# A change to a kernel

A Trainium2 kernel in raw Bass. Each change is traced through the code before it is run; then its result is given, and at the end why.

## The inputs

From the reference program:

~~~python
D_MODEL = 1024
BATCH = 1
SEQ = 512
DEPTH = 2
DEC_BATCH = 8
DEC_SEQ = 4
PAST_LEN = 2048
PAGE_SIZE = 128
HEAD_DIM = 64
N_Q_HEADS = 12
N_KV_HEADS = 4
GQA_GROUP = N_Q_HEADS // N_KV_HEADS
WINDOW = 128
Q_BLOCK = WINDOW
ROPE_THETA = 10000.0
CONV_CH = N_Q_HEADS * HEAD_DIM
CONV_W = 3
N_MEM = 256
N_X_HEADS = 4
X_DIM = N_X_HEADS * HEAD_DIM
D_FF = 4 * D_MODEL
N_MIXERS = 2
N_ATT_LAYERS = (DEPTH + 1) // 2
N_CONV_LAYERS = DEPTH // 2
ATT_IN = N_Q_HEADS * HEAD_DIM + 2 * N_KV_HEADS * HEAD_DIM + X_DIM
CONV_IN = 3 * CONV_CH + X_DIM
MIX_OUT = CONV_CH + X_DIM
EPS = 1e-6
NEG = -1e30
kernel_name = "hybrid_swa_sink_shortconv_memxattn_step"
_drawn_inputs = setup_inputs
def setup_inputs(seed: int = 0) -> dict:
    key = jax.random.key(seed)
    ks = jax.random.split(key, 24)
    f32 = jnp.float32
    def nrm(k, shape, scale=1.0):
        return jax.random.normal(k, shape, f32) * scale
    def gain(k, shape):
        return 1.0 + 0.05 * jax.random.normal(k, shape, f32)
    return {
        "x_prompt": nrm(ks[0], (BATCH, SEQ, D_MODEL)),
        "x_sample": nrm(ks[1], (DEC_BATCH, DEC_SEQ, D_MODEL)),
        "mem_prompt": nrm(ks[2], (BATCH, N_MEM, D_MODEL)),
        "cache_swa_k": nrm(ks[3], (N_ATT_LAYERS, DEC_BATCH, WINDOW, N_KV_HEADS, HEAD_DIM)),
        "cache_swa_v": nrm(ks[4], (N_ATT_LAYERS, DEC_BATCH, WINDOW, N_KV_HEADS, HEAD_DIM)),
        "state_conv": nrm(ks[5], (N_CONV_LAYERS, DEC_BATCH, CONV_W - 1, CONV_CH)),
        "cache_mem_k": nrm(ks[6], (DEPTH, DEC_BATCH, N_MEM, N_X_HEADS, HEAD_DIM)),
        "cache_mem_v": nrm(ks[7], (DEPTH, DEC_BATCH, N_MEM, N_X_HEADS, HEAD_DIM)),
        "norm_mix": gain(ks[8], (DEPTH, D_MODEL)),
        "w_in_att": nrm(ks[9], (N_ATT_LAYERS, D_MODEL, ATT_IN), D_MODEL ** -0.5),
        "q_norm_att": gain(ks[10], (N_ATT_LAYERS, HEAD_DIM)),
        "k_norm_att": gain(ks[11], (N_ATT_LAYERS, HEAD_DIM)),
        "sinks": nrm(ks[12], (N_ATT_LAYERS, N_Q_HEADS), 0.5),
        "w_in_conv": nrm(ks[13], (N_CONV_LAYERS, D_MODEL, CONV_IN), D_MODEL ** -0.5),
        "conv_w": nrm(ks[14], (N_CONV_LAYERS, CONV_W, CONV_CH), CONV_W ** -0.5),
        "norm_mem": gain(ks[15], (DEPTH, D_MODEL)),
        "w_mem_kv": nrm(ks[16], (DEPTH, D_MODEL, 2 * X_DIM), D_MODEL ** -0.5),
        "q_norm_x": gain(ks[17], (DEPTH, HEAD_DIM)),
        "k_norm_x": gain(ks[18], (DEPTH, HEAD_DIM)),
        "w_out": nrm(ks[19], (DEPTH, MIX_OUT, D_MODEL), MIX_OUT ** -0.5),
        "norm_mlp": gain(ks[20], (DEPTH, D_MODEL)),
        "w_up": nrm(ks[21], (DEPTH, D_MODEL, D_FF), D_MODEL ** -0.5),
        "w_down": nrm(ks[22], (DEPTH, D_FF, D_MODEL), D_FF ** -0.5),
    }
def setup_inputs(seed=0):
    import zlib
    import numpy as np
    out = dict(_drawn_inputs(seed))
    spreads = {}
    factors = {'q_norm_att': 5.609, 'sinks': 8.0, 'q_norm_x': 8.0}
    for name, (base, spread) in spreads.items():
        noise = np.random.default_rng([zlib.crc32(name.encode()), seed]).standard_normal(out[name].shape)
        drawn = base * np.exp(spread * noise) if base else spread * noise
        out[name] = __import__('jax').numpy.asarray(drawn.astype(out[name].dtype))
    for name, factor in factors.items():
        out[name] = (out[name] * factor).astype(out[name].dtype)
    return out
~~~

## The kernel

This version passes the check below. Parts that the changes do not touch are left out, as marked.

~~~python
from contextlib import ExitStack
import numpy as np
import concourse.bass as bass
from concourse import mybir
D = 1024
SEQ = 512
SB, ST = 8, 4
NS = SB * ST
NT = SEQ + NS
HALF = NT // 2
KC = D // 128
NMEM = 256
HD = 64
NQH, NKV, NXH = 12, 4, 4
GRP = NQH // NKV
CONVC = NQH * HD // 128
# ... lines 17 to 19 left out
QROW = 32
PAST = 2048
EPS = 1e-6
NEG = -1e30
SCALE = HD ** -0.5
DUO = 256
# ... lines 26 to 46 left out
def build_kernel(nc, xT, memT, wst, cst, rope, swakT, swav, xkT, xv, yT, o_kp, o_vp, o_cp, o_mk, o_mv,
# ... lines 48 to 51 left out
    def place(name, shape, dt=f32, at=None):
        size = int(np.prod(shape[1:])) * 4
        where = base[0] if at is None else at
        if at is None:
            base[0] += (size + 31) // 32 * 32
            assert base[0] <= nc.sbuf_usable_end, (name, base[0], nc.sbuf_usable_end)
        return nc.alloc_sbuf_tensor_at(name, shape, dt, offset=where), where
    X, _ = place("x_res", [128, KC, NT])
    act_hl, at_act = [], []
    for i in range(2):
        hi, where = place(f"act{i}_hi", [128, KC, NT], f32r)
        lo, _ = place(f"act{i}_lo", [128, KC, NT], f32r)
        act_hl.append((hi, lo))
# ... lines 65 to 70 stand in the diff
    at_s = at_v + 2 * (SEQ + 8) * 4
    sconv, _ = place("sconv", [128, CONVC, SB, ST + 2], at=at_s)
    oconv, _ = place("oconv", [128, CONVC, NT], at=at_s + CONVC * SB * (ST + 2) * 4)
    qpad1, _ = place("qpad1", [128, 2, SB, QROW], at=at_s + CONVC * (SB * (ST + 2) + NT) * 4)
    Zs = [z0, z1]
    NORM_TO = [0, 1, 1, 0]
    stage, _ = place("w_stage", [128, 2, KC, DUO])
    w_hi, at_whi = place("w_hi", [128, 2, KC, DUO], f32r)
    w_lo, at_wlo = place("w_lo", [128, 2, KC, DUO], f32r)
    wf_hl = [place(f"wf{i}", [128, 8, KC // 2, 128], f32r, at=w)[0] for i, w in enumerate((at_whi, at_wlo))]
    rstd, at_rstd = place("rstd", [128, NT])
    ptx, _ = place("ptx", [128, 2, 256], at=at_rstd)
    psq, at_psq = place("psq", [128, NT])
    pacc, _ = place("pacc", [128, NT])
    msq, at_msq = place("msq", [128, KC, NMEM])
    wsum, _ = place("w_sum", [128, 4, KC // 2, 128], at=at_msq)
    sm0, _ = place("sm0", [128, 6, 260], at=at_psq)
    sm2, _ = place("sm2", [128, 6, 260], at=at_psq + 6 * 260 * 4)
    sm = [sm0, sm1, sm2]
    tmp, at_tmp = place("tmp", [128, 6, NT])
    qs, _ = place("qs", [128, 2, SB, QROW], at=at_tmp)
# ... lines 92 to 97 stand in the diff
    nsink, _ = place("nsink", [128, 16])
    memk, _ = place("memk", [128, 2, 2, NMEM])
    memv, _ = place("memv", [128, 2, 2, NXH * HD])
    vp, at_vp = place("vp", [128, 4, NKV * HD])
    vn, _ = place("vn", [128, NKV * HD])
    xrows = [place(f"xrows{l}", [128, 2, NXH * HD], at=at_tmp + b * NT * 4)[0] for l, b in enumerate((4, 1))]
    ocross, _ = place("ocross", [128, 2, NT], at=at_vp)
    kt, at_kt = place("kt", [128, 2, SB, 132])
    memx, _ = place("memx", [128, KC, NMEM], at=at_kt)
    vb, at_vb = place("vb", [128, SB, NKV * HD])
    at_x2 = (at_vp + 31) // 32 * 32
    XF_SIZE = (KC // 2) * HALF * 4
    xf_hl = [[place(f"xf{l}_{i}", [128, 4, KC // 2, HALF], f32r, at=at_act[1 - l] + i * KC * NT * 4)[0] for i in range(2)]
             for l in range(2)]
    xf2_hl = [place(f"xf2_{i}", [128, 3, KC // 2, HALF], f32r, at=at_x2 + 3 * XF_SIZE * i)[0] for i in range(2)]
    kxs = [place(f"kx{i}", [128, 2, 4, NMEM], at=w)[0] for i, w in enumerate((at_kt, at_vb))]
    vxs = [place(f"vx{i}", [128, 2, 4, NXH * HD], at=w)[0] for i, w in enumerate((at_kt, at_vb))]
    pt, at_pt = place("pt", [128, 2, 2, 768])
    cs, _ = place("cs", [128, 2, NT], at=at_pt)
    st, _ = place("st", [128, 3, 3, 6])
    mst, _ = place("mst", [128, 4])
    kst, _ = place("kst", [128, 2, 3, NXH])
    tails, _ = place("tails", [128, CONVC, 2])
    stails, _ = place("stails", [128, CONVC, SB, 2])
    with ExitStack() as ctx:
        def sem(name):
            return ctx.enter_context(nc.semaphore(name))
        zps = [ctx.enter_context(nc.psum_tensor(f"zps{i}", [128, 2, 512], f32)) for i in range(2)]
        tps = ctx.enter_context(nc.psum_tensor("tps", [128, 2, 512], f32))
        ops = ctx.enter_context(nc.psum_tensor("ops", [128, 2, 512], f32))
        w_in = [sem(f"w_in{d}") for d in range(2)]
        w_his = [sem(f"w_his{d}") for d in range(2)]
        w_his_part, w_los_part, w_his_half, w_los_half = (sem(s) for s in ("w_his_part", "w_los_part", "w_his_half", "w_los_half"))
        zeroed, one_rdy = sem("zeroed"), sem("one_rdy")
        w_los = [sem(f"w_los{d}") for d in range(2)]
        z_full = [sem(f"z_full{s}") for s in range(2)]
        z_free = [sem(f"z_free{s}") for s in range(2)]
        ld = {n: sem("ld_" + n) for n in ("con", "con2", "mem0", "mem1", "mem2", "mem3", "w0", "w1", "w2", "w3", "x", "x1", "rope", "kt", "vb", "kx0", "kx1", "vx0", "vx1")}
        m_hi, m_sq, m_los = sem("m_hi"), sem("m_sq"), [sem(f"m_lo{l}") for l in range(2)]
        k_sq, k_ms, k_sd, k_r, k_n, k_t, mk_out = (sem(s) for s in ("k_sq", "k_ms", "k_sd", "k_r", "k_n", "k_t", "mk_out"))
        x0_sq, x0_add = sem("x0_sq"), sem("x0_add")
        a_his, a_los = sem("a_his"), sem("a_los")
# ... lines 140 to 145 stand in the diff
        u_sq, u_hi, u_lo = sem("u_sq"), sem("u_hi"), sem("u_lo")
        w_sum12, w_sum34, w_sum1, w_sum2 = sem("w_sum12"), sem("w_sum34"), sem("w_sum1"), sem("w_sum2")
        w_hi_a11, w_hi_s12, w_hi_s34 = (sem("w_hi_" + s) for s in ("a11", "s12", "s34"))
        w_lo_a11, w_lo_s12, w_lo_s34 = (sem("w_lo_" + s) for s in ("a11", "s12", "s34"))
        x_raw, x_his, x_los = sem("x_raw"), sem("x_his"), sem("x_los")
        x_sq, x_add = sem("x_sq"), sem("x_add")
        prod = {i: sem(f"prod_{i}") for i in (1, 2, 5, 6, 7)}
        t1_out, u2_out, u5_out = sem("t1_out"), sem("u2_out"), sem("u5_out")
        c11_out, c12_out, c22_out, h2_out, u_relu = (sem(s) for s in ("c11_out", "c12_out", "c22_out", "h2_out", "u_relu"))
        y_mul, u_sq2 = sem("y_mul"), sem("u_sq2")
        g_s, g_max, g_exp, g_r, g_p, g_pv, g_t, g_pt, g_o, g_ohi, g_olo = (
            sem("g_" + s) for s in ("s", "max", "exp", "r", "p", "pv", "t", "pt", "o", "ohi", "olo"))
        qp_rdy, kt_new = sem("qp_rdy"), sem("kt_new")
        c_o, c_tail, c_read, c_hi, c_lo = (sem("c_" + s) for s in ("o", "tail", "read", "hi", "lo"))
# ... lines 160 to 165 stand in the diff
        eps = eps_t[:, 0:1]
        def gain(norm, k):
            return con[:, C_G + 8 * norm + k:C_G + 8 * norm + k + 1]
        def hgain(i, a=0, b=128):
            return con[a:b, C_HG + i:C_HG + i + 1]
        def tap(j, c):
            return con[:, C_CW + 6 * j + c:C_CW + 6 * j + c + 1]
        def halves(ap2d):
            return ap2d.rearrange("p (h t) -> p h t", h=2)
        def zp(slot, n=HALF):
# ... lines 176 to 196 left out
        def bank_b(n):
            return zps[n % 2][:, 0, 0:HALF]
        def bank_c(n):
            return zps[n % 2][:, 1, 0:HALF]
        def bank_a(n):
            return ops[:, n % 2, 0:HALF]
        def half_tmp(buf, i):
            return tmp[:, buf, i * HALF:(i + 1) * HALF]
# ... lines 205 to 212 left out
        NORMS = [("att", 0, i) for i in range(8)]
        N_QX = [len(NORMS), len(NORMS) + 2]
# ... lines 215 to 225 left out
        def key_raw(tb):
            return tmp[:, 4, tb * 256:(tb + 1) * 256]
        def key_sq(tb):
            return tmp[:, tb, 0:256]
        def key_normed(tb):
            return tmp[:, 5, tb * 256:(tb + 1) * 256]
# ... lines 232 to 245 left out
        def first_sink(j):
            kind, a, b = GR[j]
            return {"swa": 6 * b, "ss": NQH}.get(kind)
# ... lines 249 to 333 left out
        def _(sp):
            for i in range(4):
                c = slice(2 * i, 2 * i + 2)
                sp.dma_start(memx[:, c, :], memT[:, c, :]).then_inc(ld[f"mem{i}"], 16)
                sp.dma_start(stage[:, 0, c], wst[0, :, c]).then_inc(ld[f"w{i}"] if i < 3 else w_in[0], 16)
            for h in range(2):
                c = slice(4 * h, 4 * h + 4)
                sp.dma_start(stage[:, 1, c], wst[1, :, c]).then_inc(w_in[1] if h else ld["w3"], 16)
            def swapped(r):
# ... lines 343 to 345 left out
                for to in range(0, 128, 32):
                    sp.dma_start(tmp[to:to + 32, 4 + r % 2, :], z0[to ^ 32:(to ^ 32) + 32, r, :]).then_inc(r_sw[r % 2], 16)
# ... lines 348 to 364 left out
            sp.wait_ge(ld["vb"], 16)
# ... lines 366 to 387 left out
        def _(pe):
            tfree, ofree = [None], [None]
            def take(cell):
                if cell[0] is not None:
                    pe.wait_ge(*cell[0])
            def panel(q, p, hi, lo, c0=0, c1=NT, ready=None, order=range(KC), between=None):
# ... lines 394 to 399 left out
                for j, k in enumerate(order):
                    if ready is not None:
                        pe.wait_ge(*ready(j))
                    for i, (w_, r_) in enumerate(((w_hi, hi), (w_hi, lo), (w_lo, hi))):
                        for h in range(parts):
                            mm = pe.matmul(zps[slot][:, h, 0:n], w_[:, d, k, w:w + 128],
                                           r_[:, k, c0 + h * n:c0 + (h + 1) * n],
                                           start=(j == 0 and i == 0), stop=(j == KC - 1 and i == 2))
                    if j == KC - 1:
                        mm.then_inc(z_full[slot], 1)
                    if between is not None:
                        between(j, mm)
            def colsum(n, cols):
# ... lines 413 to 415 left out
                    pe.wait_ge(x0_add, KC - 1)
                else:
                    pe.wait_ge(sq_acc, 1)
                take(tfree)
                parts = 2 if cols > 512 else 1
                w = cols // parts
                for h in range(parts):
                    mm = pe.matmul(tps[:, h, 0:w], ones, pacc[:, h * w:(h + 1) * w], start=True, stop=True)
# ... lines 424 to 429 stand in the diff
                    mm = pe.matmul(tps[:, h, 0:HALF], headones, tmp[:, n % 2, h * HALF:(h + 1) * HALF], start=True, stop=True)
                mm.then_inc(n_ms, 1)
                tfree[0] = (n_dev, n + 1)
            def memory_products(l, p, k):
                d, tb = p // 2, p % 2
                c = l * NMEM + tb * 128
                for i, (w_, r_) in enumerate(((w_hi, 0), (w_hi, 1), (w_lo, 0))):
                    mm = pe.matmul(zps[tb][:, d, 0:256], act_hl[1][r_][:, k, c:c + 128], w_[:, d, k, :],
                                   start=(k == 0 and i == 0), stop=(k == KC - 1 and i == 2))
                if k == KC - 1:
                    mm.then_inc(z_full[tb], 1)
# ... lines 441 to 465 left out
            def memory_sums():
                pe.wait_ge(one_rdy, 1)
                pe.wait_ge(m_sq, KC)
                for tb in range(2):
                    for k in range(KC):
                        mm = pe.matmul(tps[:, tb, 0:1], msq[:, k, tb * 128:(tb + 1) * 128], one[:, :],
                                       start=(k == 0), stop=(k == KC - 1))
                mm.then_inc(s_full, 1)
                tfree[0] = (s_sd, 1)
            def turn_keys(m):
# ... lines 476 to 479 left out
                for c in range(2):
                    mm = pe.transpose(ops[:, tb, c * 128:(c + 1) * 128], key_normed(tb)[:, c * 128:(c + 1) * 128], ident)
                mm.then_inc(k_t, 1)
                ofree[0] = (mk_out, m + 1)
            def turn_v(c):
                taken(pe, Q_ATT + 2, 2 + c)
                take(ofree)
                for t in range(4):
                    pe.transpose(ops[:, 0, t * 128:(t + 1) * 128], z0[:, 10 + c, t * 128:(t + 1) * 128], ident)
                pe.transpose(ops[0:NS, 1, 0:128], z0[:, 10 + c, SEQ:NT], ident).then_inc(v_t, 1)
                ofree[0] = (v_out, 1 + c)
            def score_pair(j, p):
                kind, a, b = GR[j]
                n = PAIR0[j] + p - PAIR0[1]
                if j == 0 and p == 0:
                    take(ofree)
                    ofree[0] = (g_max, PAIR0[1])
# ... lines 497 to 500 left out
                if j >= G_L1 and p == 0:
                    take(tfree)
                if kind == "swa":
# ... lines 504 to 506 left out
                    for hf in range(2):
                        r = slice(64 * hf, 64 * hf + 64)
                        mm = pe.matmul(score_cols(j, p, hf), z0[r, 2 + b * 3 + p, a * 128:(a + 1) * 128],
                                       z0[r, b, max(a - 1, 0) * 128:(a + 1) * 128], start=True, stop=True)
                if kind == "xp":
                    pe.wait_ge(n_out, N_QX[a] + 2)
                    pe.wait_ge(mk_out, 4)
                    for hf in range(2):
                        r, t = slice(64 * hf, 64 * hf + 64), b % 2 * 2 + p
                        mm = pe.matmul(score_cols(j, p, hf), Zs[a][r, (8 if a == 0 else 0) + b // 2, t * 128:(t + 1) * 128],
                                       memk[r, a, b // 2, :], start=True, stop=True)
                if kind == "ss":
                    pe.wait_ge(kt_new, 2)
                    pe.wait_ge(qp_rdy, 1)
                    for hf in range(2):
                        for i in range(4):
                            mm = pe.matmul(score_cols(j, p, hf)[32 * i:32 * i + 32, :], qs[:, p, 4 * hf + i, :],
                                           kt[:, p, 4 * hf + i, :], start=True, stop=True)
                if kind == "sx":
                    pe.wait_ge(qp_rdy, 2 + a)
                    for hb in range(2):
                        pe.wait_ge(ld[f"kx{hb}"], 16 * (a + 1))
                        for hp in range(2):
                            for i in range(4):
                                mm = pe.matmul(score_cols(j, p, hb)[32 * i:32 * i + 32, :], (qpad0, qpad1)[a][:, hp, 4 * hb + i, :],
                                               kxs[hb][:, hp, i, :], start=(hp == 0), stop=(hp == 1))
                mm.then_inc(g_s, 1)
                if j >= G_L1:
                    tfree[0] = (g_max, PAIR0[j] + p + 1)
            def turn_pair(j, p):
# ... lines 537 to 548 left out
                bank = tps[:, n % 2]
                for i in range(2):
                    u = 2 * p + i
                    for t in range(width(j) // 128):
                        mm = pe.transpose(bank[:, t * 256 + i * 128:t * 256 + (i + 1) * 128], sm[slot(j)][:, u, t * 128:(t + 1) * 128], ident)
                    if GR[j][0] == "ss":
                        mm = pe.transpose(bank[0:NS, 256 + i * 128:256 + (i + 1) * 128], sm[slot(j)][:, u, 160:192], ident)
                mm.then_inc(g_t, 1)
                tfree[0] = (g_pt, n + 1)
            def values(j):
# ... lines 559 to 575 left out
                for i, t in enumerate(tiles):
                    for hf in range(2):
                        h = 2 * hp + hf
                        v = vp[:, t, h * 64:(h + 1) * 64] if kind == "swa" else memv[:, a, t, h * 64:(h + 1) * 64]
                        mm = pe.matmul(ops[64 * hf:64 * hf + 64, hp, half * 256:half * 256 + n], v,
# ... lines 581 to 587 left out
            def values_ss():
# ... lines 589 to 591 left out
                for hp in range(2):
                    for hb in range(2):
# ... lines 594 to 596 left out
                        for i in range(4):
                            at = c + QROW * i
                            mm = pe.matmul(ops[32 * i:32 * i + 32, 0, c:c + 128], pts[:, 0, at:at + QROW],
                                           vb[:, 4 * hb + i, hp * 128:(hp + 1) * 128], start=False, stop=True, skip_group_check=True)
                mm.then_inc(g_o, 1)
            def turn_sample_rows():
# ... lines 603 to 606 left out
                for hp in range(2):
                    for hb in range(2):
                        c = hp * 256 + hb * 128
                        mm = pe.transpose(ops[:, 1, c:c + 128], xrows[0][:, hp, hb * 128:(hb + 1) * 128], ident)
                mm.then_inc(g_o, 1)
            def values_sx(l):
# ... lines 613 to 617 left out
                for hb in range(2):
                    pe.wait_ge(ld[f"vx{hb}"], 16 * (l + 1))
                    for i in range(4):
                        s_ = 4 * hb + i
                        for t in range(2):
                            mm = pe.matmul(ops[32 * i:32 * i + 32, 1 - l, hb * 256:(hb + 1) * 256],
                                           probs[:, t, s_ * QROW:(s_ + 1) * QROW], vxs[hb][:, t, i, :], start=(t == 0), stop=(t == 1))
                mm.then_inc(g_o, 1)
            def turn_rows(l):
# ... lines 627 to 630 left out
                for hb in range(2):
                    for c in range(2):
                        mm = pe.transpose(ops[:, l, c * 256 + hb * 128:c * 256 + (hb + 1) * 128], xrows[l][:, hb, c * 128:(c + 1) * 128], ident)
                mm.then_inc(g_o, 1)
# ... lines 635 to 651 left out
            def panel_by_halves(q, p, hi, lo):
                d, slot, w = p // 2, p % 2, (p % 2) * 128
                pe.wait_ge(z_free[slot], q * 2 + p // 2)
                for h in range(2):
                    for k in range(KC):
                        for i, (w_, r_) in enumerate(((w_hi, hi), (w_hi, lo), (w_lo, hi))):
                            mm = pe.matmul(zps[slot][:, h, 0:HALF], w_[:, d, k, w:w + 128], r_[:, k, h * HALF:(h + 1) * HALF],
                                           start=(k == 0 and i == 0), stop=(k == KC - 1 and i == 2))
                    mm.then_inc((z_half, z_full[slot])[h], 1)
            def product(i, bank, l, begin, fresh, done, n=0):
                fw, fx = PRODUCTS[i]
                fw = fw[n % 2] if i == 1 else fw
                for a in range(KC // 2):
                    if fresh:
                        pe.wait_ge(x_los, 24 * l + 6 * a + X_STEP[i])
                    for j, (pw, px) in enumerate(((0, 0), (0, 1), (1, 0))):
                        mm = pe.matmul(bank, wf_hl[pw][:, fw, a, :], x_form(l, px, fx, a)[:, 0, :], start=(begin and a == 0 and j == 0),
                                       stop=(a == KC // 2 - 1 and j == 2), skip_group_check=True)
                mm.then_inc(done, 1)
# ... lines 671 to 739 left out
                memory_panel(l, p)
            pe.wait_ge(ld["con2"], 16)
            turn_keys(0)
            turn_keys(1)
            memory_panel(1, 3)
            for i in range(12):
                panel(Q_ATT + i // 4, i % 4, *act_hl[0], ready=normed(0) if i == 0 else None,
# ... lines 747 to 754 stand in the diff
                if i == 11:
                    turn_v(0)
            attention_0()
            out_proj(Q_OUT0, 0, lambda k: (g_olo, O0_READY[k]), range(KC))
            mlp(Q_MLP0, 0, 3)
            def chunk_read(k, mm):
                if k < EARLY:
                    mm.then_inc(c_read, 1)
            for i in range(20):
# ... lines 764 to 769 left out
                if i in (1, 2):
                    headsum(N_QX[1] + i - 1)
# ... lines 772 to 784 left out
        def _(dve):
# ... lines 786 to 790 left out
            def split_lo(q, d):
                dve.wait_ge(w_his[d], q + 1)
                dve.tensor_tensor(w_lo[:, d], stage[:, d], w_hi[:, d].bitcast(f32), ALU.subtract).then_inc(w_los[d], 1)
# ... lines 794 to 796 left out
            def lo_s12(u):
                dve.wait_ge(w_hi_s12, u + 1)
                dve.tensor_tensor(w_form(1, W_S1, 2), wsum[:, 0:2], w_form(0, W_S1, 2).bitcast(f32), ALU.subtract).then_inc(w_lo_s12, 1)
# ... lines 800 to 816 left out
            def lo_s34(u):
                dve.wait_ge(w_hi_s34, u + 1)
                dve.tensor_tensor(w_form(1, W_S3, 2), wsum[:, 2:4], w_form(0, W_S3, 2).bitcast(f32), ALU.subtract).then_inc(w_lo_s34, 1)
            def lo_a11(u, n):
                dve.wait_ge(w_hi_a11, u + 1)
                dve.tensor_tensor(w_form(1, W_A11[n % 2])[:, 0], w_block(n % 2, 0, 0), w_form(0, W_A11[n % 2])[:, 0].bitcast(f32),
                                  ALU.subtract).then_inc(w_lo_a11, 1)
            def lo_a12_a22(q, n):
# ... lines 825 to 827 left out
                dve.tensor_tensor(w_form(1, W_A12, 2), src, w_form(0, W_A12, 2).bitcast(f32), ALU.subtract).then_inc(w_los[d], 1)
            def take_scaled(q, p, out, cols=NT):
                full(dve, q, p)
                if cols > 512:
                    ins = dve.tensor_tensor(halves(out), zp(p % 2), halves(rstd[:, :]), ALU.mult)
                else:
                    ins = dve.tensor_tensor(out, zps[p % 2][:, 0, 0:cols], rstd[:, 0:cols], ALU.mult)
                ins.then_inc(z_free[p % 2], 1)
            def inv_rms(n, cols):
                dve.wait_ge(s_sd, n)
                dve.reciprocal(rstd[:, 0:cols], tmp[:, 2, 0:cols]).then_inc(s_rstd, 1)
                dve.wait_ge(s_rstd, n)
            def head_norm(n):
                kind, l, i = NORMS[n]
# ... lines 842 to 848 stand in the diff
                if n != N_QX[0] + 1:
                    head_norm_out(n)
            def head_norm_out(n):
# ... lines 852 to 857 stand in the diff
                dve.tensor_tensor(z, z, cs[:, 0, :], ALU.mult)
                link(dve.tensor_tensor(other, other, cs[:, 1, :], ALU.mult))
                dve.tensor_tensor(z, z, other, ALU.add).then_inc(r_last, 1)
            def key_sums(m):
                dve.wait_ge(k_sq, m + 1)
                dve.tensor_reduce(kst[:, m % 2, 0, :], by_head(key_sq(m % 2)), mybir.AxisListType.X, ALU.add).then_inc(k_ms, 1)
            def key_norm(m):
                dve.wait_ge(k_sd, m + 1)
# ... lines 866 to 869 left out
                dve.tensor_tensor(by_head(key_normed(m % 2)), by_head(key_raw(m % 2)),
                                  kst[:, m % 2, 2, :].unsqueeze(2).broadcast_to([128, NXH, HD]), ALU.mult).then_inc(k_n, 1)
# ... lines 872 to 876 left out
            def norm_lo(n, k, norm):
                dve.wait_ge(a_his, 4 * n + k + 1)
                hi, lo = act_hl[NORM_TO[n]]
                dve.scalar_tensor_tensor(out=lo[:, k, :], in0=X[:, k, :], scalar=gain(norm, k),
                                         in1=hi[:, k, :].bitcast(f32), op0=ALU.mult, op1=ALU.subtract).then_inc(a_los, 1)
            def residual(q, m):
# ... lines 883 to 885 left out
                dve.tensor_tensor(halves(X[:, m, :]), zp(p % 2), halves(X[:, m, :]), ALU.add).then_inc(z_free[p % 2], 1)
            def scaled_residual(q, m):
                p = m % 4
                full(dve, q + m // 4, p)
                dve.tensor_tensor(halves(tmp[:, 0, :]), zp(p % 2), halves(rstd[:, :]), ALU.mult).then_inc(y_mul, 1)
                return p
            def max_pair(j, p):
# ... lines 893 to 903 left out
                for hf in range(2):
# ... lines 905 to 912 left out
                    ins = dve.tensor_tensor_reduce(out=sm[b][:, u, 0:w], in0=score_cols(j, p, hf), in1=mask, scale=-SCALE, scalar=first,
# ... lines 914 to 919 left out
            def scale(j):
                at, w = slot(j), width(j)
                if any(scaled_by(j, u) == "dve" for u in range(2 * pairs(j))):
                    dve.wait_ge(g_r, j + 1)
                for u in range(2 * pairs(j)):
                    if scaled_by(j, u) == "dve":
                        dve.tensor_scalar(sm[at][:, u, 0:w], sm[at][:, u, 0:w], st[:, at, 2, u:u + 1], None, ALU.mult).then_inc(g_pv, 1)
            def product_lo(n):
# ... lines 928 to 931 left out
                for dst, src in product_parts(n):
                    ins = dve.tensor_tensor(dst(lo, 0), src, dst(hi, 0).bitcast(f32), ALU.subtract)
                ins.then_inc(g_olo, 1)
            def attention_0():
                for j in range(1, G_L1 + 4):
                    if j == 2:
                        head_norm_out(N_QX[0] + 1)
# ... lines 939 to 952 left out
            def raw_even(l, norm, a):
# ... lines 954 to 957 left out
                dve.scalar_tensor_tensor(out=x_tmp(a, T_D5), in0=x[:, 0:HALF], scalar=gain(norm, 2 * a), in1=x_tmp(a, T_Y),
                                         op0=ALU.mult, op1=ALU.subtract).then_inc(x_raw, 1)
            def raw_odd(l, norm, a):
                x0, x1, g0, g1 = X[:, 2 * a, :], X[:, 2 * a + 1, :], gain(norm, 2 * a), gain(norm, 2 * a + 1)
                dve.scalar_tensor_tensor(out=x_tmp(a, T_D7), in0=x1[:, HALF:NT], scalar=g1, in1=x_tmp(a, T_Y),
                                         op0=ALU.mult, op1=ALU.subtract).then_inc(x_raw, 1)
# ... lines 964 to 967 left out
                dve.scalar_tensor_tensor(out=x_tmp(a, T_T4), in0=x1[:, 0:HALF], scalar=g1, in1=x_tmp(a, T_D6),
                                         op0=ALU.mult, op1=ALU.subtract).then_inc(x_raw, 1)
            def form_lo(l, norm, a, step):
# ... lines 971 to 978 left out
                dve.scalar_tensor_tensor(out=x_form(l, 1, f, a, n), in0=src, scalar=by, in1=x_form(l, 0, f, a, n).bitcast(f32),
                                         op0=ALU.mult, op1=ALU.subtract).then_inc(x_los, 1)
# ... lines 981 to 1032 left out
            def mean_square(n):
                dve.wait_ge(s_full, n)
                dve.tensor_scalar(halves(tmp[:, 0, :]), tps[:, :, 0:HALF], 1.0 / D, EPS, ALU.mult, ALU.add).then_inc(s_sd, 1)
                dve.wait_ge(s_sd, n)
                dve.reciprocal(rstd[:, :], tmp[:, 0, :]).then_inc(s_rstd, 1)
                dve.wait_ge(s_rstd, n)
            def last_residual(q, m, y0):
                p = m % 4
                for h in range(2):
# ... lines 1042 to 1046 left out
                    dve.tensor_tensor(tmp[:, 0, c], zps[p % 2][:, h, 0:HALF], rstd[:, c], ALU.mult).then_inc(y_mul, 1)
                    dve.wait_ge(y_mul, y0 + (m + 1 + h))
                    dve.tensor_tensor(X[:, m, c], tmp[:, 0, c], X[:, m, c], ALU.add).then_inc(y_half, 1)
            def mlp_group(q, l, u0, y0, stat=None, then=None, more=True, last=False):
# ... lines 1051 to 1083 left out
                for m in range(8):
# ... lines 1085 to 1098 left out
                    dve.tensor_tensor(X[:, m, :], tmp[:, 0, :], X[:, m, :], ALU.add).then_inc(z_free[p % 2], 1)
# ... lines 1100 to 1108 left out
            def memory_lo(l, k):
                cols = slice(l * NMEM, (l + 1) * NMEM)
                dve.wait_ge(m_hi, KC * l + k + 1)
                dve.scalar_tensor_tensor(out=act_hl[1][1][:, k, cols], in0=memx[:, k, :], scalar=gain(4 + l, k),
                                         in1=act_hl[1][0][:, k, cols].bitcast(f32), op0=ALU.mult,
                                         op1=ALU.subtract).then_inc(m_los[l], 1)
            dve.wait_ge(ld["con"], 16)
            for i in range(4):
                c = slice(2 * i, 2 * i + 2)
                dve.wait_ge(ld[f"mem{i}"], 16)
# ... lines 1119 to 1124 left out
                dve.tensor_tensor(w_lo[:, 0, c], stage[:, 0, c], w_hi[:, 0, c].bitcast(f32), ALU.subtract).then_inc(
                    w_los_part if i < 3 else w_los[0], 1)
            def split_lo_halves(q, d):
                for half, made, n, done in ((0, w_his_half, q + 1, w_los_half), (1, w_his[d], q + 1, w_los[d])):
                    c = slice(half * 4, half * 4 + 4)
                    dve.wait_ge(made, n)
                    dve.tensor_tensor(w_lo[:, d, c], stage[:, d, c], w_hi[:, d, c].bitcast(f32), ALU.subtract).then_inc(done, 1)
            split_lo_halves(0, 1)
            link(dve.tensor_scalar(hgain_n[:, :], con[:, C_HG:C_HG + 4], -0.5 / HD, None, ALU.mult))
# ... lines 1134 to 1159 left out
            dve.wait_ge(ld["con2"], 16)
            for i in range(12):
                q, p = Q_ATT + i // 4, i % 4
                if i == 0:
                    inv_rms(2, NT)
                if i == 11:
                    rotate_last()
                take_scaled(q, p, z0[:, i, :])
                if 0 < i < 10:
                    split_next(q, p)
# ... lines 1170 to 1177 stand in the diff
            mlp(Q_MLP0, 0, 3, (2, 1))
            def mixer_lo(n):
                c = O1_ORDER[n]
                dve.wait_ge(c_hi, n + 1)
                src = oconv[:, c, :] if c < 6 else ocross[:, c - 6, :]
                dve.tensor_tensor(act_hl[1][1][:, c, :], src, act_hl[1][0][:, c, :].bitcast(f32), ALU.subtract).then_inc(c_lo, 1)
            for i in range(20):
                q, p = Q_CONV + i // 4, i % 4
# ... lines 1186 to 1193 left out
                else:
# ... lines 1195 to 1197 left out
                    take_scaled(q, p, tmp[:, 4 if what != 1 else 5, :])
                    taken(dve, q, p)
                    if what == 1:
# ... lines 1201 to 1207 left out
                        dve.tensor_tensor(v[:, 2:SEQ + 2], tmp[:, 4, 0:SEQ], tmp[:, 5, 0:SEQ], ALU.mult)
                        link(dve.tensor_tensor(sconv[:, c, :, 2:ST + 2], by_b(tmp[:, 4, SEQ:NT]), by_b(tmp[:, 5, SEQ:NT]), ALU.mult))
                        y, ys = tmp[:, 0, 0:SEQ], by_b(tmp[:, 0, SEQ:NT])
# ... lines 1211 to 1218 left out
                    if what == 2:
                        dve.tensor_tensor(oconv[:, c, :], tmp[:, 4, :], tmp[:, 0, :], ALU.mult).then_inc(c_o, 1)
                if i in (1, 2):
                    head_norm(N_QX[1] + i - 1)
# ... lines 1223 to 1235 left out
        def _(act):
            sd_free = [None]
            def copy(out, in_, **kw):
                return act.activation(out, in_, ACT.Copy, **kw)
            def split_hi(q, d, first=False):
# ... lines 1241 to 1243 left out
                copy(w_hi[:, d], stage[:, d]).then_inc(w_his[d], 1)
# ... lines 1245 to 1247 left out
            def root(src, dst, mean_of, sem_in, n, sem_out, free):
                act.wait_ge(sem_in, n)
                if sd_free[0]:
                    act.wait_ge(*sd_free[0])
                act.activation(dst, src, ACT.Sqrt, bias=eps, scale=1.0 / mean_of).then_inc(sem_out, 1)
                sd_free[0] = free
            def root_tokens(n, cols):
                src, dst = tps[:, :, 0:HALF], halves(tmp[:, 2, :])
                root(src, dst, D, s_full, n, s_sd, (s_rstd, n))
# ... lines 1257 to 1263 stand in the diff
            def square(n):
                taken(act, *norm_panel(n))
# ... lines 1266 to 1271 stand in the diff
                b, w = slot(j), width(j) + (first_sink(j) is not None)
                act.wait_ge(g_max, PAIR0[j] + p + 1)
                for hf in range(2):
                    u = unit(j, p, hf)
                    ins = act.activation(sm[b][:, u, 0:w], sm[b][:, u, 0:w], ACT.Exp, bias=st[:, b, 0, u:u + 1],
                                         scale=-1.0, accum_out=st[:, b, 1, u:u + 1])
                if p == pairs(j) - 1:
                    ins.then_inc(g_exp, 1)
            def probs_out(j, p):
                kind, n = GR[j][0], PAIR0[j] + p
                act.wait_ge(g_t, n + 1)
                c = slice(256 * p, 256 * p + 256)
                bank = tps[:, n % 2].rearrange("p (t c) -> p t c", t=2)
                if kind == "ss":
                    copy(pts[:, 0, c], bank[:, 0])
                    ins = copy(pts[0:NS, 1, c], bank[0:NS, 1])
                elif j == J_SX[0]:
                    ins = copy(ptx[:, :, :], bank)
                elif width(j) == 128:
                    ins = copy(pt[:, j % 2, 0, c], bank[:, 0])
                else:
                    ins = copy(pt[:, j % 2, :, c], bank)
                ins.then_inc(g_pt, 1)
            def product_out(n):
# ... lines 1296 to 1298 left out
                if n == P_SS:
                    copy(xrows[0][:, :, :], ops[:, 0, :].rearrange("p (b n) -> p b n", b=2)).then_inc(g_ohi, 1)
                    return
                if n in P_ROWS:
                    l = P_ROWS.index(n)
                    copy(xrows[l][:, :, :], ops[:, 1 - l, :].rearrange("p (b n) -> p b n", b=2)).then_inc(g_ohi, 1)
                    return
                for dst, src in product_parts(n):
                    ins = copy(dst(act_hl[0][0], 0) if n < P_L0 else dst(ocross, 6), src)
                ins.then_inc(g_ohi, 1)
            def turned_v(c):
                act.wait_ge(v_t, 1 + c)
                copy(vp[:, :, c * 128:(c + 1) * 128], ops[:, 0, :].rearrange("p (t d) -> p t d", t=4))
                copy(vn[0:NS, c * 128:(c + 1) * 128], ops[0:NS, 1, 0:128]).then_inc(v_out, 1)
# ... lines 1313 to 1324 left out
            def form_hi(l, norm, a, step):
# ... lines 1326 to 1330 left out
                f, n, src, by = {1: (X_B11, 1, X[:, 2 * a, 0:HALF].unsqueeze(1), gain(norm, 2 * a)),
# ... lines 1332 to 1336 left out
                copy(x_form(l, 0, f, a, n), src, scale=by).then_inc(x_his, 1)
# ... lines 1338 to 1358 left out
            def hi_s12(q, u, n):
# ... lines 1360 to 1365 left out
                copy(w_form(0, W_S1, 2), wsum[:, 0:2]).then_inc(w_hi_s12, 1)
            def hi_s34(q, u, n):
# ... lines 1368 to 1372 left out
                copy(w_form(0, W_S3, 2), wsum[:, 2:4]).then_inc(w_hi_s34, 1)
            def hi_a11(q, u, n):
# ... lines 1375 to 1379 left out
                copy(w_form(0, W_A11[n % 2])[:, 0], w_block(n % 2, 0, 0)).then_inc(w_hi_a11, 1)
            def hi_a12_a22(q, u, n):
# ... lines 1382 to 1386 left out
                copy(w_form(0, W_A12, 2), src).then_inc(w_his[d], 1)
            def copy_t1(u, n, early):
# ... lines 1389 to 1391 left out
                copy(t1_buf(n), bank_b(n)).then_inc(t1_out, 1)
            def copy_u5(u, n, early):
# ... lines 1394 to 1396 left out
                copy(u5_buf, bank_c(n)).then_inc(u5_out, 1)
            def copy_u2(q, u, n):
# ... lines 1399 to 1403 left out
                copy(u2_buf(n), bank_b(n)).then_inc(u2_out, 1)
            def squared_1(q, u, h, n, early):
# ... lines 1406 to 1408 left out
                act.activation(tmp[:, 3, :], tmp[:, 0, :], ACT.Relu).then_inc(u_relu, 1)
# ... lines 1410 to 1426 left out
            def mlp_group(q, l, u0, early=False, stat=False, then=None, last=False, more=True):
                for n in range(4):
# ... lines 1429 to 1455 left out
                    else:
# ... lines 1457 to 1459 left out
                        copy(w_hi[:, 0], stage[:, 0]).then_inc(w_his[0], 1)
# ... lines 1461 to 1496 left out
            def memory_hi(l, k):
                copy(act_hl[1][0][:, k, l * NMEM:(l + 1) * NMEM], memx[:, k, :], scale=gain(4 + l, k)).then_inc(m_hi, 1)
            act.dma_start(con[:, 0:C_IDENT], cst[:, 0:C_IDENT]).then_inc(ld["con"], 16)
            def take_memory(l, p):
# ... lines 1501 to 1503 left out
                if p >= 2:
                    copy(memv[:, l, tb, :], zps[tb][:, p // 2, 0:256], scale=mst[:, 2 + tb:3 + tb]).then_inc(z_free[tb], 1)
# ... lines 1506 to 1508 left out
                copy(key_raw(tb), zps[tb][:, p // 2, 0:256], scale=mst[:, 2 + tb:3 + tb]).then_inc(z_free[tb], 1)
# ... lines 1510 to 1513 left out
            def root_keys(m):
                act.wait_ge(k_ms, m + 1)
                act.activation(kst[:, m % 2, 1, :], kst[:, m % 2, 0, :], ACT.Sqrt, bias=eps, scale=1.0 / HD).then_inc(k_sd, 1)
            def keys_out(m):
                l, tb = m // 2, m % 2
                act.wait_ge(k_t, m + 1)
                copy(memk[:, l, :, tb * 128:(tb + 1) * 128], ops[:, tb, 0:256].rearrange("p (c n) -> p c n", c=2),
                     scale=hgain(4 + l)).then_inc(mk_out, 1)
# ... lines 1522 to 1527 left out
            act.wait_ge(ld["con"], 16)
            for i in range(4):
                c = slice(2 * i, 2 * i + 2)
                act.wait_ge(ld[f"mem{i}"], 16)
                for k in (2 * i, 2 * i + 1):
                    memory_hi(0, k)
                if i < 3:
                    act.wait_ge(ld[f"w{i}"], 16)
                else:
                    act.wait_ge(w_in[0], 16)
                copy(w_hi[:, 0, c], stage[:, 0, c]).then_inc(w_his_part if i < 3 else w_his[0], 1)
                for k in (2 * i, 2 * i + 1):
                    act.activation(msq[:, k, :], memx[:, k, :], ACT.Square).then_inc(m_sq, 1)
            act.wait_ge(ld["w3"], 16)
            copy(w_hi[:, 1, 0:4], stage[:, 1, 0:4]).then_inc(w_his_half, 1)
            act.wait_ge(w_in[1], 16)
            copy(w_hi[:, 1, 4:8], stage[:, 1, 4:8]).then_inc(w_his[1], 1)
            act.dma_start(X[:, 0:4, :], xT[:, 0:4, :]).then_inc(ld["x"], 16)
            for k in range(KC):
                memory_hi(1, k)
            root(tps[:, :, 0:1], mst[:, 0:2].unsqueeze(2), D, s_full, 1, s_sd, (s_rstd, 1))
            act.wait_ge(w_in[0], 32)
            act.wait_ge(z_full[1], 1)
            copy(w_hi[:, 0, 0:4], stage[:, 0, 0:4]).then_inc(w_his_half, 1)
            act.dma_start(con[:, C_IDENT:C_N], cst[:, C_IDENT:C_N]).then_inc(ld["con2"], 16)
            act.dma_start(X[:, 4:8, :], xT[:, 4:8, :]).then_inc(ld["x1"], 16)
            take_memory(0, 0)
            take_memory(0, 1)
            copy(w_hi[:, 0, 4:8], stage[:, 0, 4:8]).then_inc(w_his[0], 1)
            square_key(0, 0)
            square_key(0, 1)
            act.wait_ge(ld["x"], 16)
# ... lines 1560 to 1575 left out
            act.wait_ge(ld["x1"], 16)
            for k in range(4, KC):
                norm_hi(0, k, 0)
            take_memory(1, 3)
            for k in range(3, KC):
                square_x0(k)
            split_hi(2, 1)
            keys_out(0)
# ... lines 1584 to 1589 stand in the diff
                if i in (2, 3):
                    keys_out(i)
                if i == 0:
                    act.dma_start(cs[:, :, :], rope).then_inc(ld["rope"], 16)
# ... lines 1594 to 1601 stand in the diff
                if i == 11:
                    turned_v(0)
            attention_0()
            act.wait_ge(kp_out, 16)
            act.wait_ge(vn_out, 32)
            act.wait_ge(win_out, 32)
            out_proj(Q_OUT0, 0, 2)
            mlp(Q_MLP0, 0, (2, 1), False)
            def mixer_hi(n):
# ... lines 1611 to 1615 left out
                copy(act_hl[1][0][:, c, :], oconv[:, c, :] if c < 6 else ocross[:, c - 6, :]).then_inc(c_hi, 1)
            for i in range(20):
# ... lines 1618 to 1623 left out
                if i < 2:
                    square(N_QX[1] + i)
                if i in (1, 2):
                    root_heads(N_QX[1] + i - 1)
# ... lines 1628 to 1647 left out
        def _(pool):
# ... lines 1649 to 1668 left out
            def spread_queries(src, dst):
                for h in range(4):
                    r = slice(64 * (h % 2), 64 * (h % 2) + 64)
# ... lines 1672 to 1674 left out
            def scale(j):
                kind, a, b = GR[j]
                at, w = slot(j), width(j)
                pool.wait_ge(g_r, j + 1)
                for u in range(2 * pairs(j)):
                    if scaled_by(j, u) == "dve":
                        continue
                    ins = pool.tensor_scalar(sm[at][:, u, 0:w], sm[at][:, u, 0:w], st[:, at, 2, u:u + 1], None, ALU.mult)
# ... lines 1683 to 1692 left out
            pool.memset(eps_t[:, :], EPS).then_inc(zeroed, 1)
# ... lines 1694 to 1699 left out
            pool.dma_start(kt[:, :, :, 0:128], swakT).then_inc(ld["kt"], 16)
            pool.dma_start(vb[:, :, :], swav).then_inc(ld["vb"], 16)
            pool.wait_ge(ld["rope"], 16)
# ... lines 1703 to 1708 left out
            pool.wait_ge(n_ms, N_QX[0] + 2)
            pool.memset(qs[:, :, :, :], 0.0)
            link(pool.memset(qpad0[:, :, :, :], 0.0))
            pool.wait_ge(ld["kt"], 16)
# ... lines 1713 to 1716 left out
            for c in range(6):
                if c == 5:
                    pool.wait_ge(r_last, 1)
                for hf in range(2):
                    r, at = slice(64 * hf, 64 * hf + 64), (hf * GRP + c % GRP) * ST
# ... lines 1722 to 1725 left out
            for j in range(G_L1):
                scale(j)
                if j == J_SS:
                    pool.wait_ge(g_p, scaled(j, pairs(j) - 1)[0])
                    pool.wait_ge(n_out, N_QX[0] + 2)
                    spread_queries(lambda hp: z0[:, 8 + hp, :], qpad0)
                    pool.wait_ge(qp_rdy, 2)
                if j == J_SS + 2:
                    pool.wait_ge(win_out, 32)
                    pool.wait_ge(g_s, PAIR0[J_SS + 1])
                    pool.dma_start(kxs[0][:, :, :, :], xkT[0, 0]).then_inc(ld["kx0"], 16)
                    pool.wait_ge(g_o, P_SS + 1)
                    pool.dma_start(kxs[1][:, :, :, :], xkT[0, 1]).then_inc(ld["kx1"], 16)
# ... lines 1739 to 1858 left out
~~~

## The check

Each version is built for the chip and then run in the instruction-level simulator with its race detector on. The run must end, and the outputs must be finite and agree with the reference within bounds. A version can fail by a data race, a semaphore race, a deadlock, NaN or inf, wrong values, a read of memory that it has not written, or a refusal by the build. The simulator fills memory that was never written with NaN and refuses most reads of bytes that still belong to an earlier tile.

## Change 1, to the kernel above

~~~diff
--- before.py
+++ after.py
@@ -65,6 +65,8 @@
         at_act.append(where)
     z0, _ = place("z0", [128, 12, NT], at=at_act[1])
     sm1, _ = place("sm1", [128, 6, 260], at=at_act[1] + 12 * NT * 4)
+    sq_hi, _ = place("sq_hi", [128, 2, NT], f32r, at=at_act[1] + 12 * NT * 4)
+    sq_lo, _ = place("sq_lo", [128, 2, NT], f32r, at=at_act[1] + 14 * NT * 4)
     z1, _ = place("z1", [128, 2, NT], at=at_act[0])
     at_v = at_act[0] + 2 * NT * 4
     vconv, _ = place("vconv", [128, 2, SEQ + 8], at=at_v)
@@ -92,6 +94,7 @@
     qpad0, _ = place("qpad0", [128, 2, SB, QROW], at=at_tmp + 2 * SB * QROW * 4)
     pts, _ = place("pts", [128, 2, 4 * 128], at=at_tmp + 4 * SB * QROW * 4)
     con, _ = place("con", [128, C_N])
+    head_r, _ = place("head_r", [128, 128], f32r)
     hgain_n, _ = place("hgain_n", [128, 4])
     one, _ = place("one", [128, 1])
     eps_t, _ = place("eps_t", [128, 1])
@@ -140,6 +143,7 @@
         sq_acc, pool_ch = sem("sq_acc"), sem("pool_chain")
         s_full, s_sd, s_rstd = sem("s_full"), sem("s_sd"), sem("s_rstd")
         n_sq, n_ms, n_inv, n_inv2, n_dev, n_out = (sem("n_" + s) for s in ("sq", "ms", "inv", "inv2", "dev", "out"))
+        h_rdy, n_hi, n_lo = sem("h_rdy"), sem("n_hi"), sem("n_lo")
         r_sw, r_out, r_last = [sem(f"r_sw{i}") for i in range(2)], sem("r_out"), sem("r_last")
         v_t, v_out = sem("v_t"), sem("v_out")
         ch = sem("dve_chain")
@@ -160,6 +164,10 @@
         b_out, kp_out, win_out, vn_out, stored = (sem(s) for s in ("b_out", "kp_out", "win_out", "vn_out", "stored"))
         z_half, y_half = sem("z_half"), sem("y_half")
         y_out, st_rdy = sem("y_out"), sem("st_rdy")
+        def sums_at(i):
+            return {8: (6, 7), 9: (8,), 10: (9,)}.get(i, (i - 2,) if 2 <= i < 8 else ())
+        def sums_bank(n):
+            return ops if n % 2 and n < N_QX[0] else tps
         ident = con[:, C_IDENT:C_IDENT + 128]
         ones = con[:, C_ONES:C_ONES + 128]
         headones = con[:, C_HEAD:C_HEAD + 128]
@@ -424,6 +432,18 @@
                 mm.then_inc(s_full, 1)
                 tfree[0] = (s_sd, n)
             def headsum(n):
+                if n < N_QX[1]:
+                    pe.wait_ge(h_rdy, 1)
+                    pe.wait_ge(n_lo, n + 1)
+                    free, bank = (ofree, ops) if n % 2 and n < N_QX[0] else (tfree, tps)
+                    take(free)
+                    for h in range(2):
+                        c = slice(h * HALF, (h + 1) * HALF)
+                        pe.matmul(bank[:, h, 0:HALF], head_r[:, :], sq_hi[:, n % 2, c], start=True, stop=False)
+                        mm = pe.matmul(bank[:, h, 0:HALF], head_r[:, :], sq_lo[:, n % 2, c], start=False, stop=True)
+                    mm.then_inc(n_ms, 1)
+                    free[0] = (n_dev, n + 1)
+                    return
                 pe.wait_ge(n_sq, n + 1)
                 take(tfree)
                 for h in range(2):
@@ -747,8 +767,8 @@
                       between=(lambda k, mm: colsum(2, NT) if k == 1 else None) if i == 1 else None)
                 if i in (2, 3):
                     turn_keys(i)
-                if 1 <= i <= 10:
-                    headsum(i - 1)
+                for n in sums_at(i):
+                    headsum(n)
                 if i == 10:
                     for p in range(pairs(0)):
                         score_pair(0, p)
@@ -842,7 +862,7 @@
                 dve.wait_ge(n_inv2, n + 1)
                 taken(dve, *norm_panel(n))
                 y0, y0_sq = tmp[:, 2, :], tmp[:, 3, :]
-                dve.scalar_tensor_tensor(out=halves(y0_sq), in0=tps[:, :, 0:HALF], scalar=HD * EPS, in1=halves(y0_sq),
+                dve.scalar_tensor_tensor(out=halves(y0_sq), in0=sums_bank(n)[:, :, 0:HALF], scalar=HD * EPS, in1=halves(y0_sq),
                                          op0=ALU.add, op1=ALU.mult).then_inc(n_dev, 1)
                 dve.wait_ge(n_dev, n + 1)
                 link(dve.scalar_tensor_tensor(out=y0_sq, in0=y0_sq, scalar=-3.0 * HD, in1=y0, op0=ALU.add, op1=ALU.mult))
@@ -852,6 +872,9 @@
                 src = norm_src(n)
                 dve.scalar_tensor_tensor(out=src, in0=src, scalar=hgain_n[:, norm_gain(n):norm_gain(n) + 1], in1=tmp[:, 3, :],
                                          op0=ALU.mult, op1=ALU.mult).then_inc(n_out, 1)
+            def square_lo(n):
+                dve.wait_ge(n_hi, n + 1)
+                dve.tensor_tensor(sq_lo[:, n % 2, :], tmp[:, n % 2, :], sq_hi[:, n % 2, :].bitcast(f32), ALU.subtract).then_inc(n_lo, 1)
             def rotate_last():
                 z, other = z0[:, 7, :], tmp[:, 5, :]
                 dve.wait_ge(r_sw[1], 64 * 4)
@@ -1170,8 +1193,10 @@
                 if i == 10:
                     for p in range(pairs(0)):
                         max_pair(0, p)
-                if 1 <= i <= 10:
-                    head_norm(i - 1)
+                if i < 10:
+                    square_lo(i)
+                for n in sums_at(i):
+                    head_norm(n)
             attention_0()
             dve.wait_ge(kp_out, 16)
             out_proj(Q_OUT0, 0, 2)
@@ -1257,7 +1282,7 @@
             def root_heads(n):
                 act.wait_ge(n_ms, n + 1)
                 act.wait_ge(*sd_free[0])
-                act.activation(halves(tmp[:, 2, :]), tps[:, :, 0:HALF], ACT.Abs_reciprocal_sqrt, bias=eps, scale=1.0 / HD).then_inc(n_inv, 1)
+                act.activation(halves(tmp[:, 2, :]), sums_bank(n)[:, :, 0:HALF], ACT.Abs_reciprocal_sqrt, bias=eps, scale=1.0 / HD).then_inc(n_inv, 1)
                 act.wait_ge(n_inv, n + 1)
                 act.activation(tmp[:, 3, :], tmp[:, 2, :], ACT.Square).then_inc(n_inv2, 1)
                 sd_free[0] = (n_out, n + 1)
@@ -1266,6 +1291,9 @@
                 if n >= 2:
                     act.wait_ge(n_ms, n - 1)
                 act.activation(tmp[:, n % 2, :], norm_src(n), ACT.Square).then_inc(n_sq, 1)
+                if n < N_QX[1]:
+                    act.wait_ge(n_sq, n + 1)
+                    copy(sq_hi[:, n % 2, :], tmp[:, n % 2, :]).then_inc(n_hi, 1)
             def norm_hi(n, k, norm):
                 copy(act_hl[NORM_TO[n]][0][:, k, :], X[:, k, :], scale=gain(norm, k)).then_inc(a_his, 1)
             def exp_pair(j, p):
@@ -1584,6 +1612,8 @@
             keys_out(1)
             root_keys(2)
             root_keys(3)
+            act.wait_ge(ld["con2"], 16)
+            copy(head_r[:, :], headones).then_inc(h_rdy, 1)
             for i in range(12):
                 if i:
                     split_next(Q_ATT + i // 4, i % 4)
@@ -1594,8 +1624,8 @@
                     root_tokens(2, NT)
                 if i < 10:
                     square(i)
-                if 1 <= i <= 10:
-                    root_heads(i - 1)
+                for n in sums_at(i):
+                    root_heads(n)
                 if i == 10:
                     for p in range(pairs(0)):
                         exp_pair(0, p)
~~~

### Trace

1. Hunks in order.
 - `sq_hi`, `sq_lo`: [128,2,NT] f32r at act1 +12·NT·4 and +14·NT·4, over `sm1`.
 - `head_r`: new f32r [128,128], 512 bytes per partition.
 - Semaphores `h_rdy`, `n_hi`, `n_lo`.
 - `sums_at(i)` schedules norms; `sums_bank(n)` picks `ops` or `tps`.
 - `headsum`: for n<10, two f32r matmuls per half, `n_lo` replacing `n_sq`.
 - PE, DVE and ACT loops use `sums_at`.
 - `head_norm` and `root_heads` read `sums_bank(n)`.
 - DVE `square_lo`; ACT `square` adds a copy to `sq_hi`; ACT makes `head_r` before the loop.

2. Schedule. `sums_at` gives i=2→0, 3→1, 4→2, 5→3, 6→4, 7→5, 8→6,7, 9→8, 10→9, and nothing for 0, 1, 11. So n=0..9 each appear once, ascending, identically on three engines. Counts of `n_ms`, `n_inv`, `n_dev`, `n_out` still end at 10, which is what Pool's `pool.wait_ge(n_ms, N_QX[0] + 2)` needs.

3. Bank selection. `N_QX` is [8,10]. Both `headsum` and `sums_bank` use `n % 2 and n < N_QX[0]`: odd 1,3,5,7 go to `ops`; 0,2,4,6,8,9 to `tps`. For n=10,11 the old path writes `tps`, and `sums_bank` also returns `tps`. `n_sq` still rises once per square, so `pe.wait_ge(n_sq, n + 1)` at n=10 keeps its meaning. Each half is a separate bank: start=True for hi, start=False for lo, which matches the PSUM accumulation rule in the Trainium skill (the first clears bits, the second adds).

4. Is `ops` free for headsum(1)? At i=3 `turn_keys(3)` runs first and sets `ofree[0] = (mk_out, 4)`. Then `take(free)` waits mk_out 4, given by ACT's keys_out(3) at the head of its step 3, before root_heads(1). Headsum(3) then waits n_dev 2, (5) n_dev 4, (7) n_dev 6. DVE's `n_dev` increment sits on the instruction that reads the bank, and it first waits n_inv2, so ACT's read is past too. score_pair(0,0) at i=10 takes (n_dev, 8), met in DVE step 8. No collision on `ops`.

5. And `tps`? colsum(2) at i=1 leaves (s_sd,2). Headsum(0) waits that; (2) waits n_dev 1; (4) 3; (6) 5; (8) 7; (9) 9. head_norm(8) in DVE step 9 supplies 9 before PE step 10 needs it.

6. Reuse of the two-deep buffers. ACT square(2) waits n_ms 1, and headsum(0) had waited n_lo 1, which follows DVE's reading of tmp[0] and ACT's copy. So tmp[0], sq_hi[0] and, through n_hi 3, sq_lo[0] are all free. Middle: square(8) waits n_ms 7 (headsum 6, index 0) while headsum(7) may read index 1, which is disjoint. Last: square(9) waits n_ms 8, headsum(7) done. ACT's own write-to-read is guarded by `act.wait_ge(n_sq, n + 1)`.

7. Could this lock up? At step 2 PE does panel 2, turn_keys(2), headsum(0), needing n_lo 1 from DVE step 0. That needs ACT square(0), after root_tokens, fed by colsum in panel 1; DVE's inv_rms is met by the same. ACT square(2) waits headsum(0), then DVE square_lo(2), then root_heads(0) and head_norm(0) proceed. At step 8, headsum(6) needs n_lo 7 and n_dev 5, headsum(7) needs n_lo 8 and n_dev 6; steps 6 and 7 gave all four. ACT then does square(8), root_heads(6), and root_heads(7) after n_out 7, which DVE's head_norm(6) supplies before head_norm(7). At step 10 headsum(9) precedes the scores, DVE's max_pair(0) precedes head_norm(9), and neither needs the other backwards.

8. Does ACT block longer and starve weight splitting? Formerly at step i it waited for headsum(i-1), issued by PE after panel i; now it waits for headsum(i-2), also after panel i. The ACT-to-PE distance is unchanged. SP and Pool are less visible: n_out r+1 now comes one step later for r≤6, and SP's order of weight loads against `swapped(r)` is in left-out lines. That stays open.

9. Bytes under sq_hi/sq_lo. act1 hi and lo are 8·2176 bytes each, contiguous since 17408 divides by 32. z0 takes chunks 0..11, sq_hi 12..13, sq_lo 14..15, ending exactly at the end of act1_lo. The earlier content is memory forms, read by PE in memory panels. square(0) is behind `taken(act, *norm_panel(n))`, a DVE release after panel 0's z_full; the Trainium skill says matmuls complete in program order, so those reads are finished.

10. `sm1` overlaps both. Group 0's slot function is not printed, though `sm = [sm0, sm1, sm2]` points to sm0 for j=0. Group 1 is first handled in DVE `attention_0`, after head_norm(9), which implies n_ms 10, hence headsum(9) has read sq_hi/sq_lo. Were j=0 in sm1, max_pair(0) would still follow g_s from score matmuls issued by PE after headsum(9), with in-order completion.

11. Pool's memsets of `qs` and `qpad0` cover tmp buffers 0 and 1. n_ms 10 implies n_lo 10, so DVE's square_lo(9) read and ACT's copy are over.

12. `head_r`: ACT waits con2 and copies; PE waits `h_rdy`. Both matmul operands are f32r, and N is 272. The root applies scale=1/HD, consistent with headones being 0/1, exact after rounding. hi+lo retains the square's precision as the panels already do, so values hold.

13. Space. Up to tmp: 87040 + 49152 + 6528 + 8192 + 13056 = 163968. Small tiles hgain_n, one, eps_t and nsink 160; memk/memv 8192; vp/vn 5120; kt 8448; vb 8192; pt 12288; the rest 800. Sum 207168, plus con and 512. Against about 212,800, con may reach about 5,100 bytes, roughly 1,280 columns. C_N is not printed; three 128-wide blocks, gains, taps and a few masks plausibly stay below. Aliases from vp onward all shift together, so relative overlaps hold.

14. Weighing. No printed line yields a fault. The riskiest new access is headsum's odd sums in `ops` among key transposes and scores, closed by the shared `ofree` cell with (mk_out, 4), then (n_dev, n+1). The remaining doubts are SP's unseen order and C_N. The forecast is a pass.

Verdict before the run: it passes the check (chance of passing: 84 in 100).

### Result

The version passed the check. It also gave the right result on a Trainium2 chip.

## Why change 1 passed

A near version deadlocked:

~~~text
DeadlockException: Deadlock detected!
simulate(): machine quiescent with 20 timeline(s) still parked — deadlock:
  core 0 I-11381: parked on SemWait { wait: SyncWait { sync_type: semaphore, id: 164, ant_name: Some("r_sw0"), wait_mode: sem_ge_imm, wait_value: Some(64), wait_reg: None }, receive_overhead_ns: 35 }
  core 0 I-150: parked on SemWait { wait: SyncWait { sync_type: semaphore, id: 145, ant_name: Some("mk_out"), wait_mode: sem_ge_imm, wait_value: Some(4), wait_reg: None }, receive_overhead_ns: 0 }
[cut]
~~~

From that version to this one:

~~~diff
--- before.py
+++ after.py
@@ -1613,4 +1613,6 @@
             root_keys(2)
             root_keys(3)
+            act.wait_ge(ld["con2"], 16)
+            copy(head_r[:, :], headones).then_inc(h_rdy, 1)
             for i in range(12):
                 if i:
~~~

Most easily broken: the new constant `head_r`, whose readiness gates every head sum in the attention loop. `headsum` opens with `pe.wait_ge(h_rdy, 1)`, and the only printed increment is `copy(head_r[:, :], headones).then_inc(h_rdy, 1)`, placed before ACT's loop and behind `act.wait_ge(ld["con2"], 16)`. The rule, from the code: a wait for 1 needs an increment that does not depend on the wait itself or on anything behind it in the waiter's queue.

The near version lacks those two lines. PE then likely stops in headsum(0) at i=2, after turn_keys(2). `n_ms` stays 0, so no head_norm completes and the row swaps raising `r_sw0` likely never start; I-11381 waits for 64. turn_keys(3) at i=3 is never issued, so `mk_out` can reach only 3; I-150 waits for 4. PE is held earlier, so I-150 likely belongs to another queue, perhaps the memory-key store. The printed part of the message does not name `h_rdy`.

In the passing version headsum(0) proceeds, turn_keys(3) and keys_out(3) give the fourth `mk_out`, and headsum(1) may use `ops`.

The trace in hindsight. Step 12 decided it: "ACT waits con2 and copies; PE waits `h_rdy`" names the pair whose absence hung the near version, though step 14 ranked the `ops` sharing as riskier.

One false generalisation, step 8: "now it waits for headsum(i-2)". That holds for i=2 to 7; i=8 serves 6 and 7, while i=9 and 10 serve 8 and 9, which is i-1. The conclusion is unaffected.

The bank waits and the byte total of 207168 recount correctly. Step 13 guessed C_N and step 8 left SP's order open, both on left-out lines; the build settles space and the simulator pass SP's order there, and the chip run gave the right result.

To carry over. When a change adds a constant that another engine must prepare, check that its ready semaphore has an increment independent of the first consumer's wait; then follow what the consumer's in-order queue would withhold if it stalled there.
